# A change to a kernel

A Trainium2 kernel in raw Bass. Each change is traced through the code before it is run; then its result is given, and at the end why.

## The inputs

From the reference program:

~~~python
D_MODEL = 1024
BATCH = 1
SEQ = 1024
DEPTH = 1
DEC_BATCH = 1
DEC_SEQ = 256
PAST_LEN = 128
GRID_W = 64
WIN_H = 8
WIN_W = 16
NA_HEADS = 8
NA_HEAD_DIM = 64
D_NA = NA_HEADS * NA_HEAD_DIM
RWKV_HEADS = 8
RWKV_HEAD_DIM = 64
D_RWKV = RWKV_HEADS * RWKV_HEAD_DIM
DECAY_LORA = 64
ICLR_LORA = 64
GATE_LORA = 128
N_DIR = 2
D_FF = 4 * D_MODEL
N_BRANCH = 2
D_SHIFT = 3 * D_RWKV + N_DIR * DECAY_LORA + N_DIR * ICLR_LORA + GATE_LORA
D_IN = 3 * D_NA + D_SHIFT + N_BRANCH * D_MODEL
RMS_EPS = 1e-6
GN_EPS = 64e-5
kernel_name = 'hybrid_natten_rwkv7_encoder'
_drawn_inputs = setup_inputs
def setup_inputs(seed: int = 0) -> dict:
    key = jax.random.key(seed)
    ks = jax.random.split(key, 32)
    f32 = jnp.float32
    def nrm(k, shape, scale):
        return jax.random.normal(k, shape, f32) * scale
    return {
        'x_prompt': nrm(ks[0], (BATCH, SEQ, D_MODEL), 1.0),
        'x_sample': nrm(ks[1], (DEC_BATCH, DEC_SEQ, D_MODEL), 1.0),
        'w_in': nrm(ks[2], (DEPTH, D_MODEL, D_IN), D_MODEL ** -0.5),
        'b_gate': nrm(ks[3], (DEPTH, N_BRANCH * D_MODEL), 0.1),
        'rpb': nrm(ks[4], (DEPTH, NA_HEADS, 2 * WIN_H - 1, 2 * WIN_W - 1), 0.1),
        'mu_prev': jax.random.uniform(ks[5], (DEPTH, D_SHIFT), f32, 0.0, 0.5),
        'mu_next': jax.random.uniform(ks[6], (DEPTH, D_SHIFT), f32, 0.0, 0.5),
        'w0': jax.random.uniform(ks[7], (DEPTH, N_DIR, D_RWKV), f32, -6.0, -0.5),
        'w2': nrm(ks[8], (DEPTH, N_DIR, DECAY_LORA, D_RWKV), 0.1),
        'a0': nrm(ks[9], (DEPTH, N_DIR, D_RWKV), 0.1),
        'a2': nrm(ks[10], (DEPTH, N_DIR, ICLR_LORA, D_RWKV), 0.1),
        'g2': nrm(ks[11], (DEPTH, GATE_LORA, D_RWKV), GATE_LORA ** -0.5),
        'k_k': 0.85 + nrm(ks[12], (DEPTH, D_RWKV), 0.02),
        'k_a': 1.0 + nrm(ks[13], (DEPTH, D_RWKV), 0.02),
        'r_k': nrm(ks[14], (DEPTH, RWKV_HEADS, RWKV_HEAD_DIM), 0.1),
        'ln_w': 1.0 + nrm(ks[15], (DEPTH, D_RWKV), 0.02),
        'ln_b': nrm(ks[16], (DEPTH, D_RWKV), 0.02),
        'w_proj_a': nrm(ks[17], (DEPTH, D_NA, D_MODEL), D_NA ** -0.5),
        'w_proj_b': nrm(ks[18], (DEPTH, D_RWKV, D_MODEL), D_RWKV ** -0.5),
        'w_out': nrm(ks[19], (DEPTH, D_MODEL, D_MODEL), D_MODEL ** -0.5),
        'w_up': nrm(ks[20], (DEPTH, D_MODEL, D_FF), D_MODEL ** -0.5),
        'w_down': nrm(ks[21], (DEPTH, D_FF, D_MODEL), D_FF ** -0.5),
        'norm_pre_mix': 1.0 + nrm(ks[22], (DEPTH, D_MODEL), 0.02),
        'norm_post_mix': 1.0 + nrm(ks[23], (DEPTH, D_MODEL), 0.02),
        'norm_pre_ffn': 1.0 + nrm(ks[24], (DEPTH, D_MODEL), 0.02),
        'norm_post_ffn': 1.0 + nrm(ks[25], (DEPTH, D_MODEL), 0.02),
    }
def setup_inputs(seed=0):
    import zlib
    import numpy as np
    out = dict(_drawn_inputs(seed))
    spreads = {}
    factors = {'k_k': 10.674,
     'k_a': 3.349,
     'ln_w': 11.079,
     'ln_b': 12.224,
     'norm_post_mix': 10.631,
     'norm_pre_ffn': 39.087,
     'norm_post_ffn': 58.468,
     'rpb': 6.24}
    for name, (base, spread) in spreads.items():
        noise = np.random.default_rng([zlib.crc32(name.encode()), seed]).standard_normal(out[name].shape)
        drawn = base * np.exp(spread * noise) if base else spread * noise
        out[name] = __import__('jax').numpy.asarray(drawn.astype(out[name].dtype))
    for name, factor in factors.items():
        out[name] = (out[name] * factor).astype(out[name].dtype)
    return out
~~~

## The kernel

This version passes the check below. Parts that the changes do not touch are left out, as marked.

~~~python
import concourse.bass as bass
from concourse import mybir
from contextlib import ExitStack
import math
F32, F32R = mybir.dt.float32, mybir.dt.float32r
ACT = mybir.ActivationFunctionType
ALU = mybir.AluOpType
AX = mybir.AxisListType
P = 128
D = 1024
KD = D // P
TP, TS = 1024, 256
T = TP + TS
NT = T // P
GROUPS = ((0, 512), (512, 512), (1024, 256))
NG = len(GROUPS)
GRID_W = 64
WIN_H, WIN_W = 8, 16
HD = 64
CT = 4
D_SH = 1920
E_SH = D_SH // P
DFF = 4096
FG = 16
FT = DFF // P // FG
C = 64
NC = T // C
NC_P = TP // C
BT = 256
NB = T // BT
NB_P = TP // BT
GR = BT // C
# ... lines 33 to 35 left out
P_BANK, U_BANK, GRAM_BANK, TOK_BANK = 4, 5, 6, 7
LEVELS = 5
# ... lines 38 to 41 left out
PM_RK = 62
NPC = 9
PM_EPS = PM_RK + CT * NPC
PM_ZERO = PM_EPS + 3
PM_N = PM_ZERO + 1
(W0A, W0B, A0A, A0B, K_K, K_A, R_K, LN_W, LN_B, K_1A) = range(10)
CN_ID, CN_ONES, CN_MEAN = 0, 128, 256
CN_HEADS, CN_ROWS = 384, 416
CN_N = 544
# ... lines 51 to 54 left out
CS_N = CS_I + 2 * C
E_B0, E_G0 = 12, 27
E_WL, E_AL, E_GL = 12, 13, 14
def bcast(ap, n):
    return ap.to_broadcast([ap.shape[0], n])
def split_tiles(ctx, nc, name, shape):
    return [ctx.enter_context(nc.sbuf_tensor(f"{name}{part}", shape, mybir.dt.float32r))[
        tuple(slice(None) for _ in shape)] for part in ("h", "l")]
class Steps:
    def __init__(self, eng, sem, base=0):
        self.eng, self.sem, self.base, self.n = eng, sem, base, 0
    def mark(self, ins):
        self.n += 1
        ins.then_inc(self.sem, 1)
    def wait(self):
        self.eng.wait_ge(self.sem, self.base + self.n)
# ... lines 71 to 80 left out
def placed(nc, name, offset, shape, kind=F32):
    return nc.alloc_sbuf_tensor_at(name, shape, kind, offset=offset)[tuple(slice(None) for _ in shape)]
def carve(nc, regions):
    left = [list(r) for r in regions]
    def place(name, shape):
        size = -(-4 * math.prod(shape[1:]) // 32) * 32
        spot = next(r for r in left if r[1] - r[0] >= size)
# ... lines 88 to 94 stand in the diff
        def sem(n):
            sems.append(nc.alloc_semaphore("sc_" + n))
            return sems[-1]
        cs = sb("sc_cs", [P, CS_N])
# ... lines 99 to 103 left out
        place = lambda p: slice(32 * p, 32 * p + 2)
        full_piece = lambda p: slice(min(GROUPS[p][0], T - 512), min(GROUPS[p][0], T - 512) + 512)
        in_piece = lambda p: slice(512 - GROUPS[p][1], 512)
        placed = slice(0, 32 * NG)
# ... lines 108 to 114 stand in the diff
        AR = [sb(f"sc_ar{n}", [P, 4, 2, BT]) for n in range(2)]
# ... lines 116 to 122 stand in the diff
        VT = sb("sc_vt", [P, NC, C])
        GM = [sb(f"sc_gm{g}", [P, 2, 4, C]) for g in range(GR)]
        TK = [sb(f"sc_tk{g}", [P, 2, 2, C]) for g in range(GR)]
        XYS = [sb(f"sc_xy{h}", [P, HALF, 2, 2, C]) for h in range(2)]
# ... lines 127 to 129 left out
        S = [sb(f"sc_s{n}", [P, 2, C]) for n in range(2)]
        kept = sb("sc_kept", [P, 2, C])
        ps = ctx.enter_context(nc.psum_tensor("sc_ps", [P, 8, 512], F32))
# ... lines 133 to 148 left out
        lora_out = lambda n, u: ps[:, TOK_BANK if u else GRAM_BANK, n * BT:(n + 1) * BT]
        cs_in, lora_in, scaled = sem("cs_in"), [sem(f"lora_in{c}") for c in range(CT)], sem("scaled")
        z_ps, tw_ready, ta_ready, lw_ready, icl_ready, cum_ready = (
            sem("z_ps"), sem("tw"), sem("ta"), sem("lw"), sem("icl"), sem("cum"))
        neg_ready, exps_ready, prep_own, arr_ready, icl_used = (
            sem("neg"), sem("exps"), sem("prep_own"), sem("arr"), sem("icl_used"))
        first_b = sem("first_b")
# ... lines 156 to 162 left out
        sqk_ready, ss_ps, nrm_ready, rn_ready, rnb_ps, kk_ready = (
            sem("sqk"), sem("ss_ps"), sem("nrm"), sem("rn"), sem("rnb_ps"), sem("kk"))
# ... lines 165 to 167 left out
        rk_ready, rkk_ready, bonus_ps, bv_ready, t_ready, gate_ps, out_ready = (
            sem("rk"), sem("rkk"), sem("bonus_ps"), sem("bv"), sem("t"), sem("gate_ps"), sem("out"))
        ob_high, ob_low, wbh_done, wb_split = sem("obh"), sem("obl"), sem("wbh"), sem("wb")
        wb_in = [sem(f"wb_in{j}") for j in range(2)]
        block = ctx.enter_context(nc.Block())
        heads = (slice(0, HD), slice(HD, P))
# ... lines 174 to 195 left out
        def slot(q, u, g):
            ct, i = divmod(q, NB)
            at = i * GR + g
            near = min(at, NC - 1 - at)
            far = (at >= NC - 1 - at) == (u == 0)
            base = (0, 2 * GR, 4 * GR)[near // GR] if ct % 2 == 0 else (2 * GR, 0, 4 * GR)[near // GR]
# ... lines 202 to 205 left out
        def nth(q, l, g):
            return ((q * 2 + g // HALF) * LEVELS + l) * HALF + g % HALF + 1
        def side_step(t):
            return divmod(t // 2 - 1 if t % 2 == 0 else t // 2, NB)
        def turn_of(ct, p):
# ... lines 211 to 220 stand in the diff
        def _(pool):
            own = Steps(pool, prep_own)
            def prepare(q):
# ... lines 224 to 226 left out
                pool.wait_ge(icl_ready, q + 1)
                pool.wait_ge(cum_ready, 2 * q + 2)
                own.mark(nc.gpsimd.tensor_scalar(fac[:, :, :], icl[:, :, :], col(ct, K_A), k1a[:, ct:ct + 1],
# ... lines 230 to 236 stand in the diff
                pool.wait_ge(icl_used, q)
                kd = kds[ct % 2]
# ... lines 239 to 250 left out
                own.wait()
# ... lines 252 to 258 left out
                for u in range(2):
                    at = (i if u == 0 else NB - 1 - i) * BT
# ... lines 261 to 267 left out
                nc.gpsimd.tensor_tensor(r, both_blocks(raw_r, i), cum[:, :, :], ALU.mult).then_inc(arr_ready, 1)
            def prepare_first():
                r, b, k = (AR[0][:, n, :, :] for n in (1, 2, 3))
                pool.wait_ge(icl_ready, 1)
                own.mark(nc.gpsimd.tensor_scalar(fac[:, :, :], icl[:, :, :], col(0, K_A), k1a[:, 0:1],
                                                 ALU.mult, ALU.add))
                own.wait()
                own.mark(nc.gpsimd.tensor_tensor(k, fac[:, :, :], both_blocks(sT[:, CT, :], 0), ALU.mult))
                own.wait()
                own.mark(nc.gpsimd.tensor_copy(both_blocks(kds[0][:, :], 0), k))
# ... lines 278 to 287 stand in the diff
                                        ).then_inc(rkk_ready, 1)
            def plus_bonus(ct):
# ... lines 290 to 321 left out
            pool.wait_ge(ob_low, c + NG)
        @block.tensor
# ... lines 324 to 336 stand in the diff
            def gram_products(q, g):
                n = q * GR + g
                pe.wait_ge(arr_ready, q + 1)
# ... lines 340 to 457 left out
            def full(bank, lhsT, rhs, p, done):
                w = GROUPS[p][1]
                nc.tensor.matmul(ps[:, bank, 0:w], lhsT, rhs[:, piece(p)], start=True, stop=True
                                 ).then_inc(done, 1)
            def by_head(bank, sq, done):
                for p in range(NG):
                    last = nc.tensor.matmul(ps[32 * p:32 * p + 32, bank, :], by_heads, sq[:, full_piece(p)],
                                            start=True, stop=True)
                last.then_inc(done, 1)
            def back(bank, norm, p, done):
                w = GROUPS[p][1]
                nc.tensor.matmul(ps[:, bank, 0:w], by_row[place(p), :], norm[place(p), in_piece(p)], start=True, stop=True
                                 ).then_inc(done, 1)
# ... lines 471 to 473 left out
            def piece_out(ct, i, p, bank):
# ... lines 475 to 478 left out
                if i == 1:
                    pe.wait_ge(rkk_ready, ct)
                    full(bank, rk_ones[:, c, :], kds[c % 2], p, bonus_ps)
                if i == 2:
# ... lines 483 to 494 stand in the diff
                    return
                ct, i = side_step(t)
                if t % 2 == 0 and has_side(ct, i):
# ... lines 498 to 506 left out
                        taken(ct, i, 2)
                    if spot == 4:
# ... lines 509 to 540 stand in the diff
            flip(0, 1)
            for t in range(PAIRS + 1):
# ... lines 543 to 624 left out
            for p in range(NG):
                full(p, mean, y[c % 2], p, mean_ps)
            pe.wait_ge(sqy_ready, CT * NG)
            by_head(GRAM_BANK, sq, var_ps)
# ... lines 629 to 637 stand in the diff
                for p in range(NG):
                    at, w = part.start - in_piece(p).start, GROUPS[p][1]
                    if at >= 0:
                        last = nc.tensor.matmul(ps[:, p, at:at + 256], by_row[place(p), :], norms[1][place(p), part],
                                                start=True, stop=True)
# ... lines 643 to 649 stand in the diff
                ct = q // NB
# ... lines 651 to 654 left out
                elif q == 1:
                    act.wait_ge(arr_ready, 1)
                elif q:
                    act.wait_ge(icl_used, q - 1)
                for u in range(2):
                    last = nc.scalar.activation((icl if n else lw)[:, u, :], lora_out(n, u), ACT.Tanh, scale=0.5,
                                                bias=half_bias[:, ct, 2 * n + u:2 * n + u + 1])
# ... lines 662 to 671 left out
            def k_square(ct, p):
                nc.scalar.activation(sq[:, piece(p)], sT[:, ct + CT, piece(p)], ACT.Square, scale=col(ct, K_K)
                                     ).then_inc(sqk_ready, 1)
            def y_square(ct, p):
# ... lines 676 to 682 stand in the diff
                act.wait_ge(var_ps, ct + 1)
                nc.scalar.activation(norms[1][placed, :], ps[placed, bank, :], ACT.Sqrt, scale=1.0 / HD,
                                     bias=params[placed, PM_EPS + 1:PM_EPS + 2]).then_inc(std_ready, 1)
            def token_copy(q, g):
# ... lines 687 to 691 left out
                nc.scalar.activation(TK[g][:, :, :, :].rearrange("p u n t -> p u (n t)"), tok_out[:, :, 0:2 * C],
                                     ACT.Copy).then_inc(tok_ready, 1)
            def keep(q, g):
# ... lines 695 to 698 left out
                for u in range(2):
                    last = nc.scalar.activation(kept[:, u, :], S[n % 2][:, u, :], ACT.Copy,
                                                scale=edge[q % 2][:, g, u:u + 1])
                last.then_inc(kept_ready, 1)
            def flip_copy(q, h):
                act.wait_ge(flip_ps, q * GR + h * HALF + HALF)
                nc.scalar.activation(XYS[h][:, :, Y_AT, 1, :], flips_out, ACT.Copy).then_inc(flipped, 1)
            def level_copy(q, l, g):
                act.wait_ge(xy_ps, nth(q, l, g))
                if l < LEVELS - 1:
                    nc.scalar.activation(XY[g][:, :, :, :].rearrange("p n u t -> p n (u t)"), yx_out[g],
                                         ACT.Copy).then_inc(xy_ready, 1)
                else:
                    nc.scalar.activation(XY[g][:, Y_AT, :, :], y_out[g], ACT.Copy).then_inc(xy_ready, 1)
            def p_copy(q, g):
                act.wait_ge(p_ps, q * GR + g + 1)
                nc.scalar.activation(PT[g][:, :, :], p_out, ACT.Copy).then_inc(p_ready, 1)
# ... lines 716 to 724 stand in the diff
            decays(0, 0)
# ... lines 726 to 816 left out
        def _(dve):
# ... lines 818 to 822 left out
            def cumulate(q, u):
                way = slice(None) if u == 0 else slice(None, None, -1)
                dve.wait_ge(lw_ready, q + 1)
                if q:
                    dve.wait_ge(arr_ready, q)
# ... lines 828 to 847 left out
            def turn(q, g):
# ... lines 849 to 852 left out
            def state(q, g):
# ... lines 854 to 862 left out
                for u in range(2):
# ... lines 864 to 866 left out
                    else:
# ... lines 868 to 882 stand in the diff
            def normed_y(ct, p, bank):
# ... lines 884 to 888 left out
            def bonus_out(ct, p, bank):
                dve.wait_ge(bonus_ps, ct * NG + turn_of(ct, p) + 1)
                nc.vector.tensor_tensor(bv[:, piece(p)], sT[:, ct + 2 * CT, piece(p)],
                                        ps[:, bank, 0:GROUPS[p][1]], ALU.mult).then_inc(bv_ready, 1)
# ... lines 893 to 897 left out
            def gated(ct, p, bank):
                dve.wait_ge(t_ready, ct + 1)
                dve.wait_ge(gate_ps, ct * NG + turn_of(ct, p) + 1)
# ... lines 901 to 919 left out
            def norm_part(t, l):
                ct, i = divmod(t // 2, NB)
                if l == LEVELS - 1:
                    return
# ... lines 924 to 930 stand in the diff
                                        joins[:, l, :].rearrange("p (u t) -> p u t", u=2), ALU.mult
                                        ).then_inc(q_ready, 1)
            def collect(q, g):
                ct, i = divmod(q, NB)
                at = i * GR + g
# ... lines 936 to 945 left out
            def start_group(q, g):
                begin(q, g)
# ... lines 948 to 954 stand in the diff
                    at = (NB - 1) * BT * u
                    au, ku, cu = (by_chunk(ap) for ap in (a[:, u, :], kk[0][:, at:at + BT], cum[:, u, :]))
                    now, old = (slice(1, C), slice(0, C - 1)) if u == 0 else (slice(0, C - 1), slice(1, C))
                    edge_at = 0 if u == 0 else C - 1
                    nc.vector.tensor_tensor(au[:, :, now], ku[:, :, now], cu[:, :, old], ALU.mult)
# ... lines 960 to 978 stand in the diff
                                        ).then_inc(rk_ready, 1)
# ... lines 980 to 1048 left out
def front(nc, a, params, cn, ident, st, H, sT, bias, at_s, at_r, v_even, v_odd):
    E_QK, NDR, NX = 2 * CT, 2 * WIN_H - 1, 4
    with ExitStack() as ctx:
# ... lines 1052 to 1054 left out
        sem = lambda n: ctx.enter_context(nc.semaphore("fr_" + n))
# ... lines 1056 to 1066 left out
        w_raw = [in_r(f"wr{j}", at_w + (2 * j + 1) * D, [P, D]) for j in range(2)]
        cms = in_r("cm", at_w + 4 * D, [P, GRID_W])
        ps = ctx.enter_context(nc.psum_tensor("fr_ps", [P, 8, 512], F32))
# ... lines 1070 to 1072 left out
        x_in, w_in = [sem(f"x_in{j}") for j in range(NX)], [sem(f"w_in{j}") for j in range(2)]
        wv_in = [sem(f"wv_in{k}") for k in range(KD // 2)]
        sq_done, rms_ready, rstd_ready, xn_ready, turned, h_ready, high, low = (
            sem("sq"), sem("rms"), sem("rstd"), sem("xn"), sem("turned"), sem("h"), sem("high"), sem("low"))
# ... lines 1077 to 1265 left out
def attention(nc, params, w_in, bias, v_even, v_odd, ident, qk, oT, at_r, gate_w, gate_raw):
    ROWS = []
    for base, tokens in ((0, TP), (TP, TS)):
        rows = tokens // GRID_W
# ... lines 1270 to 1274 left out
    NB = 4
    assert NR % NB == 0
    NODD = (TP - GRID_W) // P
    heads = [slice(h * HD, (h + 1) * HD) for h in range(2)]
    with ExitStack() as ctx:
        zero = params[:, PM_ZERO:PM_ZERO + 1]
        put = lambda n, floats, shape: placed(nc, "at_" + n, at_r + 4 * (NODD * CT * P + floats), shape)
        sem = lambda n: ctx.enter_context(nc.semaphore("at_" + n))
# ... lines 1283 to 1297 left out
        def unit(n):
            return (n // NR,) + ROWS[n % NR]
# ... lines 1300 to 1312 left out
        def _(pool):
            PART, PARTS = D // 4, 4
# ... lines 1315 to 1400 left out
        def _(dve):
# ... lines 1402 to 1412 left out
            def inverse(n):
                b = n % NB
                dve.wait_ge(exped, n + 1)
                nc.vector.reciprocal(st[b][:, 3:4], st[b][:, 2:3]).then_inc(summed, 1)
# ... lines 1417 to 1426 left out
            for n in range(UNITS + 4):
                if n < UNITS:
                    biases(n)
                if 1 <= n <= UNITS:
                    inverse(n - 1)
                    normal(n - 1)
# ... lines 1433 to 1441 stand in the diff
        put = lambda n, floats, shape, kind=F32, base=at_r: placed(nc, "gp_" + n, base + 4 * floats, shape, kind)
        sem = lambda n: ctx.enter_context(nc.semaphore("gp_" + n))
        sga = put("sg", 0, [P, T])
        gm = [put(f"gm{j}", (1 + 2 * j) * T, [P, 2, T]) for j in range(2)]
        raw = [put(f"raw{j}", (1 + j) * T, [P, T]) for j in range(2)]
        acc = [put(f"acc{j}", (3 + j) * T, [P, T]) for j in range(2)]
        c0 = put("c0", 5 * T, [P, E_SH])
        ps = ctx.enter_context(nc.psum_tensor("gp_ps", [P, 8, 512], F32))
        o_raw = sT[:, 0:CT, :]
        o = [put(f"o{part}", slot * T, [P, CT, T], F32R, at_s) for part, slot in (("h", 3 * CT - 1), ("l", 0))]
        half = CT * P
# ... lines 1453 to 1456 left out
            sem("wa_in"), sem("high"), sem("split"), sem("oh"), sem("ol"), sem("wah"), sem("wal"))
        gemm, gated, merged = sem("gemm"), sem("gated"), sem("merged")
# ... lines 1459 to 1466 stand in the diff
            if n < E_G:
                return unit(n // 2, (n % 2 + 1) * NG)
            return unit(KD, (n - E_G + 1) * NG)
        @block.sync
        def _(sp):
            def load(n):
                if n >= NW:
                    sp.wait_ge(gemm, tile_end(n - NW))
                sp.dma_start(w_raw[n % NW], w_in[tile_of[n], :, :]).then_inc(w_ld[n % NW], 16)
            load(READY)
            with nc.allow_non_contiguous_dma(reason="half rows of the projection"):
                sp.dma_start(wa_raw, w_proj[:, :, 0:CT * P].rearrange("c p n -> p c n")).then_inc(wa_in, 16)
            for c in range(KD):
                for n in (2 * c + NW, 2 * c + NW + 1):
                    load(n)
                sp.wait_ge(gated, (c + 1) * 2 * NG)
                sp.wait_ge(merged, (c + 1) * NG)
# ... lines 1484 to 1491 stand in the diff
                high, low = w[n % NW]
                pool.wait_ge(w_ld[n % NW], (n // NW + (n % NW >= READY)) * 16)
                nc.gpsimd.tensor_tensor(high, w_raw[n % NW], zero_like(high, zero), ALU.add
                                        ).then_inc(high_done, 1)
                pool.wait_ge(high_done, n - READY + 1)
                nc.gpsimd.tensor_tensor(low, w_raw[n % NW], high.bitcast(F32), ALU.subtract
                                        ).then_inc(split, 1)
# ... lines 1499 to 1513 stand in the diff
                for g, (t0, tn) in enumerate(GROUPS):
                    b = bank_free(u0 + g)
# ... lines 1516 to 1519 left out
            def branch(c):
                pe.wait_ge(wal_done, c + 1)
                pe.wait_ge(ol_done, CT)
                for g, (t0, tn) in enumerate(GROUPS):
                    b = bank_free(unit(c, 2 * NG + g))
                    for k in range(CT):
                        last = products(nc, ps[:, b, 0:tn], [a[:, c, k * P:(k + 1) * P] for a in wa],
                                        [a[:, k, t0:t0 + tn] for a in o], k == 0, k == CT - 1)
                    last.then_inc(gemm, 1)
            for c in range(KD):
# ... lines 1530 to 1537 stand in the diff
                nc.scalar.activation(o[0][:, k, :], o_raw[:, k, :], ACT.Copy).then_inc(oh_done, 1)
            act.wait_ge(wa_in, 16)
            for c in range(KD):
                nc.scalar.activation(wa[0][:, c, :], wa_raw[:, c, :], ACT.Copy).then_inc(wah_done, 1)
            for c in range(KD):
                if c >= 2:
                    act.wait_ge(stored[c % 2], c // 2 * 16)
                for half in range(2):
                    for g, (t0, tn) in enumerate(GROUPS):
                        u = unit(c, half * NG + g)
                        act.wait_ge(gemm, u + 1)
                        if half == 0 and c:
# ... lines 1550 to 1556 stand in the diff
                if i >= 2:
                    act.wait_ge(shifted, i - 1)
# ... lines 1559 to 1570 stand in the diff
            for k in range(CT):
                dve.wait_ge(oh_done, k + 1)
# ... lines 1573 to 1578 left out
            nc.vector.tensor_tensor(c0[:, :], params[:, PM_MUP:PM_MUP + E_SH],
                                    params[:, PM_MUN:PM_MUN + E_SH], ALU.add).then_inc(c0_ready, 1)
            dve.wait_ge(c0_ready, 1)
            nc.vector.tensor_scalar(c0[:, :], c0[:, :], -1.0, 1.0, ALU.mult, ALU.add).then_inc(c0_ready, 1)
            for c in range(KD):
                if c >= 2:
                    dve.wait_ge(stored[c % 2], c // 2 * 16)
                for g, (t0, tn) in enumerate(GROUPS):
# ... lines 1587 to 1593 stand in the diff
            for i, e in enumerate(ORDER):
                j = i % 2
                for region, (lo, hi) in enumerate(((0, TP), (TP, T))):
                    n = 2 * i + region + 1
                    dve.wait_ge(raw_ready, i * NG + NG - 1 + region)
# ... lines 1599 to 1605 left out
                    nc.vector.scalar_tensor_tensor(
# ... lines 1607 to 1612 stand in the diff
    with ExitStack() as ctx:
        zero = params[:, PM_ZERO:PM_ZERO + 1]
        sem = lambda n: ctx.enter_context(nc.semaphore("ff_" + n))
        ps = ctx.enter_context(nc.psum_tensor("ff_ps", [P, 8, 512], F32))
# ... lines 1617 to 1634 left out
        w_raw = wu_raw + wd_raw
# ... lines 1636 to 1639 left out
        sq = [in_r(f"sq{j}", 2 * FT * T + (2 + j) * 512, [P, 512]) for j in range(2)]
# ... lines 1641 to 1643 left out
        wbh_done, wb_split, woh_done, wo_split = sem("wbh"), sem("wb"), sem("woh"), sem("wo")
# ... lines 1645 to 1663 left out
        NU, ND, NW = FT * NG, NT * 2, 2 * FT
# ... lines 1665 to 1972 left out
            def inverse(n):
                s = st[:, n, :]
                dve.wait_ge(rms, n + 1)
                nc.vector.reciprocal(s[:, 8:9], s[:, 7:8]).then_inc(inv, 1)
# ... lines 1977 to 2017 left out
def encoder(nc, a, out):
    dram = lambda n, s: nc.dram_tensor(n, s, F32).ap()
    x1_dram, gm_dram = dram("x1_dram", [T, D]), dram("gm_dram", [KD, P, 2, T])
    with ExitStack() as ctx:
        sb = lambda n, s: ctx.enter_context(nc.sbuf_tensor(n, s, F32))
        params, cn, st = sb("params", [P, PM_N]), sb("cn", [P, CN_N]), sb("stats", [P, NT, 9])
        ident, ones, mean, by_row = (cn[:, c:c + P] for c in (CN_ID, CN_ONES, CN_MEAN, CN_ROWS))
        by_heads = cn[:, CN_HEADS:CN_HEADS + 32]
        at_h = -(-nc.sbuf_base // 32) * 32
        at_s = at_h + 2 * KD * T * 4
        at_r = at_s + E_SH * T * 4
        at_wb = at_r + KD * D * 4
        at_end = nc.sbuf_usable_end // 32 * 32
        H = split_tiles(ctx, nc, "h", [P, KD, T])
        sT = sb("sT", [P, E_SH, T])
        half = CT * P
        wb = [[placed(nc, f"wb{j}{part}", at_wb + (2 * j + n) * half * 4, [P, half], F32R)
               for n, part in enumerate("hl")] for j in range(4)]
        wb_raw = [placed(nc, f"wbr{j}", at_wb + (2 * j + 1) * half * 4, [P, half]) for j in range(4)]
        ob = [placed(nc, f"ob{part}", at_s + slot * T * 4, [P, CT, T], F32R) for part, slot in (("h", CT), ("l", 0))]
        qk = sT[:, 0:2 * CT, :]
        bias = sT[:, 2 * CT:2 * CT + 3, :].rearrange("p n t -> p (n t)").rearrange("p (n k) -> p n k", n=CT)
        v_even = placed(nc, "v_even", at_s + (2 * CT + 3) * T * 4, [P, NT, half])
        v_odd = placed(nc, "v_odd", at_r, [P, (TP - GRID_W) // P, half])
        at_gw = [at_end - 2 * D * 4, at_end - 4 * D * 4, at_r + (5 * T + 16) * 4]
        gate_w = [[placed(nc, f"gw{j}{part}", at + n * D * 4, [P, D], F32R) for n, part in enumerate("hl")]
                  for j, at in enumerate(at_gw)]
# ... lines 2045 to 2054 stand in the diff
    eye = np.eye(P, dtype=np.float32)
    heads = np.kron(np.eye(2, dtype=np.float32), np.ones((HD, HD), np.float32))
    by_heads, by_row = np.zeros((P, 32), np.float32), np.zeros((P, P), np.float32)
# ... lines 2058 to 2066 left out
    before = [s < t, s > t]
# ... lines 2068 to 2076 left out
    cs = np.tile(np.concatenate(parts, axis=1), (2, 1)).astype(np.float32)
# ... lines 2078 to 2088 left out
    rows = lambda w: np.ascontiguousarray(
        w.reshape(w.shape[0] // P, P, w.shape[1]).transpose(1, 0, 2))
    w_in = a["w_in"][0]
# ... lines 2092 to 2095 left out
    params = np.concatenate([col(a["mu_prev"][0]), col(a["mu_next"][0]), col(a["b_gate"][0]),
                             col(a["norm_pre_mix"][0]), col(a["norm_pre_ffn"][0]), per_pair, eps], axis=1)
    w2, a2, g2 = (a[n][0].reshape(P, CT, P).transpose(1, 0, 2) for n in ("w2", "a2", "g2"))
    lora = np.zeros((CT, P, 5, P), np.float32)
    for d in range(2):
        half = slice(d * HD, (d + 1) * HD)
# ... lines 2102 to 2108 left out
    cn, cs, cm = host_constants()
# ... lines 2110 to 2132 left out
~~~

## The check

Each version is built for the chip and then run in the instruction-level simulator with its race detector on. The run must end, and the outputs must be finite and agree with the reference within bounds. A version can fail by a data race, a semaphore race, a deadlock, NaN or inf, wrong values, a read of memory that it has not written, or a refusal by the build. The simulator fills memory that was never written with NaN and refuses most reads of bytes that still belong to an earlier tile. The race detector takes semaphore waits and drains, with what follows from them, as order. Queue order serves between TensorE's matmuls and transposes, except in the row-tile case below; on another engine it does not order a compute instruction's write after an earlier compute instruction's read, whatever the distance. It also counts as data races, when nothing orders them, two engines on one PSUM bank and 32-partition quadrant, reads included; two matmuls from different row tiles of one tiling mode into one bank and quadrant; and two Pool instructions in which different Q7 cores both read or both write the same 16 partitions, the cores being counted from each operand's start partition. A wait on an engine's compute instruction covers its earlier compute instructions. Most reads of SBUF or PSUM bytes last written under another tensor's name are refused, padding included.

## Change 1, to the kernel above

~~~diff
--- before.py
+++ after.py
@@ -88,7 +88,8 @@
         spot[0] += size
         return nc.alloc_sbuf_tensor_at(name, shape, F32, offset=spot[0] - size)
     return place
-def scan_mixer(nc, lora, params, cn_scan, w_proj, ident, ones, mean, by_heads, by_row, sT, ob, regions, wb, wb_raw):
+def scan_mixer(nc, lora, params, cn_scan, w_proj, ident, ones, mean, by_heads, by_row, sT, ob, regions, wb, wb_raw,
+               first_kk, first_wl):
     with ExitStack() as ctx:
         sb = carve(nc, regions)
         sems = []
@@ -108,7 +109,8 @@
         PARTS = 512 // C
         EXTRA = (3, P_BANK, U_BANK)
         GATE_BANK = (TOK_BANK, GRAM_BANK, 3)
-        wl = sb("sc_lora", [P, CT, 5, P])
+        later_wl = sb("sc_lora", [P, CT - 1, 5, P])
+        wl = [first_wl] + [later_wl[:, c, :, :] for c in range(CT - 1)]
         k1a, half_bias = sb("sc_k1a", [P, CT]), sb("sc_hb", [P, CT, 4])
         rk_ones = sb("sc_rk", [P, CT, P])
         norms = [sb(f"sc_n{n}", [P, 512]) for n in range(2)]
@@ -116,7 +118,7 @@
         edge = [sb(f"sc_edge{n}", [P, GR, 2]) for n in range(2)]
         lw, cum, neg, icl, fac = (sb(f"sc_{n}", [P, 2, BT]) for n in ("lw", "cum", "neg", "icl", "fac"))
         by_chunk = lambda ap: ap.rearrange("p (n t) -> p n t", t=C)
-        kk = [sb(f"sc_kk{n}", [P, T]) for n in range(2)]
+        kk = [first_kk, sb("sc_kk1", [P, T])]
         kds = [sb(f"sc_kds{n}", [P, T]) for n in range(2)]
         y = [sb(f"sc_y{n}", [P, T]) for n in range(2)]
         sq, bv = (sb(f"sc_{n}", [P, T]) for n in ("sq", "bv"))
@@ -211,10 +213,9 @@
             return p if ct == CT - 1 else (0, 2, 1)[p]
         @block.sync
         def _(sp):
-            for ct in range(CT):
-                sp.dma_start(wl[:, ct, :, :], lora[ct, :, :, :]).then_inc(lora_in[ct], 16)
-                if ct == 0:
-                    sp.dma_start(cs[:, :], cn_scan).then_inc(cs_in, 16)
+            sp.dma_start(cs[:, :], cn_scan).then_inc(cs_in, 16)
+            for ct in range(1, CT):
+                sp.dma_start(wl[ct], lora[ct, :, :, :]).then_inc(lora_in[ct], 16)
             for j in range(2):
                 sp.dma_start(wb_raw[j], w_proj[j, :, CT * P:2 * CT * P]).then_inc(wb_in[j], 16)
         @block.gpsimd
@@ -230,7 +231,8 @@
                                                  ALU.mult, ALU.add))
                 if q >= 2:
                     pool.wait_ge(tok_ps, (q - 1) * GR)
-                pool.wait_ge(kk_ready, (ct + 1) * NG)
+                if ct:
+                    pool.wait_ge(kk_ready, ct * NG)
                 own.mark(nc.gpsimd.tensor_tensor(b, both_blocks(kk[ct % 2][:, :], i), icl[:, :, :], ALU.mult))
                 own.wait()
                 nc.gpsimd.tensor_tensor(k, fac[:, :, :], both_blocks(raw_k, i), ALU.mult).then_inc(icl_used, 1)
@@ -278,10 +280,8 @@
                 pool.wait_ge(exps_ready, 1)
                 nc.gpsimd.tensor_tensor(r, both_blocks(sT[:, 0, :], 0), cum[:, :, :], ALU.mult)
                 own.wait()
-                own.mark(nc.gpsimd.tensor_tensor(k, k, neg[:, :, :], ALU.mult))
-                nc.gpsimd.tensor_copy(edge[0][:, :, 0], cum[:, 0, C - 1:BT:C])
-                pool.wait_ge(first_b, 2)
-                nc.gpsimd.tensor_copy(edge[0][:, :, 1], cum[:, 1, BT - C::-C]).then_inc(arr_ready, 1)
+                nc.gpsimd.tensor_tensor(k, k, neg[:, :, :], ALU.mult).then_inc(arr_ready, 1)
+                pool.wait_ge(first_b, 3)
             def bonus_in(ct):
                 pool.wait_ge(arr_ready, (ct + 1) * NB)
                 nc.gpsimd.tensor_tensor(kds[ct % 2][:, :], sT[:, ct, :], kds[ct % 2][:, :], ALU.mult
@@ -324,13 +324,14 @@
         def _(pe):
             def lora_products(q):
                 ct, i = divmod(q, NB)
-                pe.wait_ge(lora_in[ct], 16)
+                if ct:
+                    pe.wait_ge(lora_in[ct], 16)
                 if q:
                     pe.wait_ge(ta_ready, q)
                 for n, slab in enumerate((E_WL, E_AL)):
                     for u in range(2):
                         at = (i if u == 0 else NB - 1 - i) * BT
-                        last = nc.tensor.matmul(lora_out(n, u), wl[heads[u], ct, 2 * n + u, :],
+                        last = nc.tensor.matmul(lora_out(n, u), wl[ct][heads[u], 2 * n + u, :],
                                                 sT[heads[u], slab, at:at + BT],
                                                 start=True, stop=True)
                 last.then_inc(z_ps, 1)
@@ -483,12 +484,12 @@
                     pe.wait_ge(rs_ready, ct * PARTS)
                     back(bank, norms[1], p, rsb_ps)
                 if i == 3:
-                    pe.wait_ge(rn_ready, (ct + 2) * PARTS)
+                    pe.wait_ge(rn_ready, (ct + 1) * PARTS)
                     back(bank, norms[0], p, rnb_ps)
                 if i == 4:
-                    full(bank, wl[:, c, 4, :], sT[:, E_GL, :], p, gate_ps)
+                    full(bank, wl[c][:, 4, :], sT[:, E_GL, :], p, gate_ps)
             def taken(ct, i, n):
-                base = (ct + 1 if i == 3 else ct - 1) * NG
+                base = (ct if i == 3 else ct - 1) * NG
                 pe.wait_ge(done_of[i], base + n)
             def side(t, spot):
                 if t < 1:
@@ -509,32 +510,26 @@
                         taken(ct, i, 3)
                 if t % 2 and i == 0 and ct + 1 < CT:
                     if spot == 5:
-                        pe.wait_ge(sqk_ready, (ct + 2) * NG)
+                        pe.wait_ge(sqk_ready, (ct + 1) * NG)
                         by_head(TOK_BANK, sq, ss_ps)
                     if spot == 4:
-                        pe.wait_ge(nrm_ready, ct + 2)
+                        pe.wait_ge(nrm_ready, ct + 1)
                 if t % 2 and i == 1 and ct > 0:
                     if spot == 2:
                         pe.wait_ge(sqy_ready, ct * NG)
                         by_head(GRAM_BANK, sq, var_ps)
                     if spot == 3:
                         pe.wait_ge(std_ready, ct)
-            pe.wait_ge(sqk_ready, NG)
-            by_head(3, sq, ss_ps)
             lora_products(0)
-            pe.wait_ge(rn_ready, PARTS)
             pe.wait_ge(cs_in, 16)
-            for p in range(NG):
-                back(p, norms[0], p, rnb_ps)
-            pe.wait_ge(nrm_ready, 1)
             pe.wait_ge(ta_ready, 1)
+            pe.wait_ge(first_b, 3)
             for g in range(HALF):
                 gram_products(0, g)
                 by_token(0, g)
             pe.wait_ge(masked, HALF)
             pe.wait_ge(tok_ready, HALF)
             lora_products(1)
-            pe.wait_ge(kk_ready, NG)
             pe.wait_ge(rk_ready, CT)
             pe.wait_ge(ta_ready, 2)
             flip(0, 0)
@@ -629,9 +624,9 @@
             pe.wait_ge(rkk_ready, CT)
             for p in range(NG):
                 full(EXTRA[p], rk_ones[:, c, :], kds[c % 2], p, bonus_ps)
-            full(GATE_BANK[0], wl[:, c, 4, :], sT[:, E_GL, :], 0, gate_ps)
+            full(GATE_BANK[0], wl[c][:, 4, :], sT[:, E_GL, :], 0, gate_ps)
             pe.wait_ge(std_ready, CT)
-            full(GATE_BANK[1], wl[:, c, 4, :], sT[:, E_GL, :], 1, gate_ps)
+            full(GATE_BANK[1], wl[c][:, 4, :], sT[:, E_GL, :], 1, gate_ps)
             for n in range(2):
                 pe.wait_ge(rs_ready, c * PARTS + (n + 1) * PARTS // 2)
                 part = slice(n * 256, (n + 1) * 256)
@@ -643,7 +638,7 @@
                         if n:
                             last.then_inc(rsb_ps, 1)
             pe.wait_ge(bv_ready, c * NG + 1)
-            full(GATE_BANK[2], wl[:, c, 4, :], sT[:, E_GL, :], 2, gate_ps)
+            full(GATE_BANK[2], wl[c][:, 4, :], sT[:, E_GL, :], 2, gate_ps)
         @block.scalar
         def _(act):
             def lora_tanh(q, n):
@@ -676,7 +671,7 @@
                 act.wait_ge(yc_ready, ct * NG + turn_of(ct, p) + 1)
                 nc.scalar.activation(sq[:, piece(p)], y[ct % 2][:, piece(p)], ACT.Square).then_inc(sqy_ready, 1)
             def k_norm(ct, bank):
-                act.wait_ge(ss_ps, ct + 1)
+                act.wait_ge(ss_ps, ct)
                 nc.scalar.activation(norms[0][placed, :], ps[placed, bank, :], ACT.Sqrt,
                                      bias=params[placed, PM_EPS + 2:PM_EPS + 3]).then_inc(nrm_ready, 1)
             def y_std(ct, bank):
@@ -716,9 +711,6 @@
             def u_copy(q, g):
                 act.wait_ge(u_ps, q * GR + g + 1)
                 nc.scalar.activation(UT[g][:, :, :], u_out, ACT.Copy).then_inc(u_ready, 1)
-            for p in range(NG):
-                k_square(0, p)
-            k_norm(0, 3)
             act.wait_ge(scaled, 2)
             lora_tanh(0, 0)
             lora_tanh(0, 1)
@@ -868,15 +860,12 @@
                         last = nc.vector.scalar_tensor_tensor(out, s_out[:, u, :], by, kept[:, u, :],
                                                               ALU.mult, ALU.add)
                 last.then_inc(s_ready, 1)
-            def inverse(ready, turn, norm, done):
-                dve.wait_ge(ready, turn + 1)
-                nc.vector.reciprocal(norm[placed, :], norm[placed, :]).then_inc(done, PARTS)
             def inverse_part(ready, turn, norm, done, k):
                 dve.wait_ge(ready, turn + 1)
                 part = slice(k * C, (k + 1) * C)
                 nc.vector.reciprocal(norm[placed, part], norm[placed, part]).then_inc(done, 1)
             def unit_k(ct, p, bank):
-                dve.wait_ge(rnb_ps, ct * NG + (p if ct == 0 else (0, 2, 1)[p]) + 1)
+                dve.wait_ge(rnb_ps, (ct - 1) * NG + (0, 2, 1)[p] + 1)
                 nc.vector.scalar_tensor_tensor(kk[ct % 2][:, piece(p)], sT[:, ct + CT, piece(p)], col(ct, K_K),
                                                ps[:, bank, 0:GROUPS[p][1]], ALU.mult, ALU.mult
                                                ).then_inc(kk_ready, 1)
@@ -924,7 +913,7 @@
                 if i == 2 and ct > 0:
                     inverse_part(std_ready, ct - 1, norms[1], rs_ready, t % 2 * (LEVELS - 1) + l)
                 if i == 3 and ct + 1 < CT:
-                    inverse_part(nrm_ready, ct + 1, norms[0], rn_ready, t % 2 * (LEVELS - 1) + l)
+                    inverse_part(nrm_ready, ct, norms[0], rn_ready, t % 2 * (LEVELS - 1) + l)
             def join(q, l, g):
                 dve.wait_ge(q_ps, nth(q, l, g))
                 nc.vector.tensor_tensor(Q1[g][:, :, :], q_out[g],
@@ -948,7 +937,6 @@
                 turn(q, g)
             def first_arrays():
                 a, b = (AR[0][:, n, :, :] for n in (0, 2))
-                dve.wait_ge(kk_ready, NG)
                 nc.vector.tensor_tensor(b, both_blocks(kk[0][:, :], 0), icl[:, :, :], ALU.mult).then_inc(first_b, 1)
                 dve.wait_ge(exps_ready, 1)
                 for u in range(2):
@@ -960,19 +948,18 @@
                     nc.vector.tensor_copy(au[:, :, edge_at], ku[:, :, edge_at])
                 dve.wait_ge(first_b, 1)
                 nc.vector.tensor_tensor(b, b, neg[:, :, :], ALU.mult).then_inc(first_b, 1)
+                nc.vector.tensor_copy(edge[0][:, :, 0], cum[:, 0, C - 1:BT:C])
+                nc.vector.tensor_copy(edge[0][:, :, 1], cum[:, 1, BT - C::-C]).then_inc(first_b, 1)
             per_pair = params[:, PM_RK:PM_RK + CT * NPC].rearrange("p (c n) -> p c n", n=NPC)
             nc.vector.tensor_scalar(half_bias[:, :, :], per_pair[:, :, 0:4], 0.5, None, ALU.mult
                                     ).then_inc(scaled, 1)
             nc.vector.tensor_scalar(k1a[:, :], per_pair[:, :, K_A], -1.0, 1.0, ALU.mult, ALU.add
                                     ).then_inc(scaled, 1)
-            inverse(nrm_ready, 0, norms[0], rn_ready)
             half(0, 0)
             dve.wait_ge(cs_in, 16)
             cumulate(0, 0)
             cumulate(0, 1)
             half(0, 1)
-            for p in range(NG):
-                unit_k(0, p, p)
             first_arrays()
             for ct in range(CT):
                 nc.vector.tensor_scalar(rk_ones[:, ct, :], ones, col(ct, R_K), None, ALU.mult
@@ -1433,9 +1420,11 @@
                 if n >= 4:
                     out_rows(n - 4)
             dve.wait_ge(o_ready, UNITS)
-def gates_and_shifted(nc, w_in, w_proj, params, H, sT, at_s, at_r, w, w_raw, gm_dram):
+def gates_and_shifted(nc, w_in, w_proj, lora, params, by_heads, by_row, H, sT, at_s, at_r, w, w_raw, gm_dram, kk,
+                      wl):
     E_G, NW, READY = 2 * KD, len(w), 2
-    ORDER = [E_WL, E_AL, E_GL] + list(range(E_WL))
+    ORDER = [E_WL, E_AL, E_GL, CT] + [e for e in range(E_WL) if e != CT]
+    K_AT = ORDER.index(CT)
     tile_of = [n // 2 + n % 2 * KD + E_G0 for n in range(E_G)] + [e + E_B0 for e in ORDER]
     with ExitStack() as ctx:
         zero = params[:, PM_ZERO:PM_ZERO + 1]
@@ -1459,8 +1448,16 @@
         raw_ready, c0_ready, own_scaled, prev_added, shifted, lora_done = (
             sem("raw"), sem("c0"), sem("own"), sem("prev"), sem("shifted"), sem("lora"))
         stored = [sem(f"stored{j}") for j in range(2)]
+        lora_in, k_squared, k_summed, k_root, k_inverse, k_spread, k_unit = (
+            sem("lora_in"), sem("k_squared"), sem("k_summed"), sem("k_root"), sem("k_inverse"), sem("k_spread"),
+            sem("k_unit"))
+        k_sq, k_norm = sT[:, 2 * CT + 3, :], sT[0:32 * NG, 2 * CT + 2, 0:512]
+        k_col = params[:, PM_RK + K_K:PM_RK + K_K + 1]
+        K_BANK = 7
         block = ctx.enter_context(nc.Block())
         UN = 3 * NG
+        def bank(u):
+            return u % 8 if u < UN * KD else (u - UN * KD) % K_BANK
         def unit(c, r):
             return c * UN + r
         def tile_end(n):
@@ -1484,8 +1481,11 @@
                 sp.dma_start(gm_dram[c, :, :, :], gm[c % 2][:, :, :]).then_inc(stored[c % 2], 16)
             for n in range(E_G + NW, E_G + E_SH):
                 load(n)
+            sp.wait_ge(shifted, E_SH - 1)
+            sp.dma_start(wl, lora[0, :, :, :]).then_inc(lora_in, 16)
             for j in range(2):
                 sp.wait_ge(stored[j], KD // 2 * 16)
+            sp.wait_ge(lora_in, 16)
         @block.gpsimd
         def _(pool):
             for n in range(READY, E_G + E_SH):
@@ -1499,15 +1499,16 @@
         @block.tensor
         def _(pe):
             def bank_free(u):
-                if u >= 8:
-                    c, r = divmod(u - 8, UN)
+                before = [v for v in range(u) if bank(v) == bank(u)]
+                if before:
+                    c, r = divmod(before[-1], UN)
                     if c >= KD:
-                        pe.wait_ge(raw_ready, u - 8 - unit(KD, 0) + 1)
+                        pe.wait_ge(raw_ready, before[-1] - unit(KD, 0) + 1)
                     elif r < 2 * NG:
                         pe.wait_ge(gated, c * 2 * NG + r + 1)
                     else:
                         pe.wait_ge(merged, c * NG + r - 2 * NG + 1)
-                return u % 8
+                return bank(u)
             def project(n, u0):
                 if n >= READY:
                     pe.wait_ge(split, n - READY + 1)
@@ -1530,8 +1531,28 @@
                 project(2 * c, unit(c, 0))
                 project(2 * c + 1, unit(c, NG))
                 branch(c)
+            def k_sums():
+                pe.wait_ge(k_squared, 1)
+                pe.wait_ge(merged, KD * NG)
+                for p, (t0, tn) in enumerate(GROUPS):
+                    at = min(t0, T - 512)
+                    last = nc.tensor.matmul(ps[32 * p:32 * p + 32, K_BANK, :], by_heads, k_sq[:, at:at + 512],
+                                            start=True, stop=True)
+                last.then_inc(k_summed, 1)
+            def k_back(p):
+                tn = GROUPS[p][1]
+                pe.wait_ge(k_inverse, 1)
+                if p:
+                    pe.wait_ge(k_unit, p)
+                rows = slice(32 * p, 32 * p + 2)
+                nc.tensor.matmul(ps[:, K_BANK, 0:tn], by_row[rows, :], k_norm[rows, 512 - tn:512],
+                                 start=True, stop=True).then_inc(k_spread, 1)
             for i in range(E_SH):
                 project(E_G + i, unit(KD, i * NG))
+                if i == K_AT + 3:
+                    k_sums()
+                if K_AT + 6 <= i < K_AT + 6 + NG:
+                    k_back(i - K_AT - 6)
         @block.scalar
         def _(act):
             for k in range(CT):
@@ -1550,7 +1571,7 @@
                             act.wait_ge(merged, (c - 1) * NG + g + 1)
                         out = gm[c % 2][:, 1, t0:t0 + tn] if half else sga[:, t0:t0 + tn]
                         at = PM_BG + half * KD + c
-                        nc.scalar.activation(out, ps[:, u % 8, 0:tn], ACT.Sigmoid, bias=params[:, at:at + 1]
+                        nc.scalar.activation(out, ps[:, bank(u), 0:tn], ACT.Sigmoid, bias=params[:, at:at + 1]
                                              ).then_inc(gated, 1)
             act.wait_ge(stored[0], KD // 2 * 16)
             for i in range(E_SH):
@@ -1559,12 +1580,20 @@
                 for g, (t0, tn) in enumerate(GROUPS):
                     u = unit(KD, i * NG + g)
                     act.wait_ge(gemm, u + 1)
-                    nc.scalar.activation(raw[i % 2][:, t0:t0 + tn], ps[:, u % 8, 0:tn], ACT.Copy
+                    nc.scalar.activation(raw[i % 2][:, t0:t0 + tn], ps[:, bank(u), 0:tn], ACT.Copy
                                          ).then_inc(raw_ready, 1)
                 if i == 4:
                     act.wait_ge(shifted, 3)
                     nc.scalar.activation(sT[:, E_GL, :], sT[:, E_GL, :], ACT.Sigmoid).then_inc(lora_done, 1)
                     nc.scalar.activation(sT[:, E_WL, :], sT[:, E_WL, :], ACT.Tanh).then_inc(lora_done, 1)
+                if i == K_AT + 2:
+                    act.wait_ge(shifted, K_AT + 1)
+                    nc.scalar.activation(k_sq, sT[:, CT, :], ACT.Square, scale=k_col).then_inc(k_squared, 1)
+                if i == K_AT + 4:
+                    act.wait_ge(k_summed, 1)
+                    nc.scalar.activation(k_norm, ps[0:32 * NG, K_BANK, :], ACT.Sqrt,
+                                         bias=params[0:32 * NG, PM_EPS + 2:PM_EPS + 3]).then_inc(k_root, 1)
+            nc.scalar.preload_act_table(ACT.Tanh)
             act.wait_ge(lora_done, 2)
         @block.vector
         def _(dve):
@@ -1587,7 +1616,7 @@
                     u = unit(c, 2 * NG + g)
                     dve.wait_ge(gemm, u + 1)
                     dve.wait_ge(gated, c * 2 * NG + g + 1)
-                    nc.vector.tensor_tensor(gm[c % 2][:, 0, t0:t0 + tn], sga[:, t0:t0 + tn], ps[:, u % 8, 0:tn],
+                    nc.vector.tensor_tensor(gm[c % 2][:, 0, t0:t0 + tn], sga[:, t0:t0 + tn], ps[:, bank(u), 0:tn],
                                             ALU.mult).then_inc(merged, 1)
             dve.wait_ge(c0_ready, 2)
             dve.wait_ge(stored[1], KD // 2 * 16)
@@ -1607,6 +1636,15 @@
                         sT[:, e, lo:hi - 1], raw[j][:, lo + 1:hi], params[:, PM_MUN + e:PM_MUN + e + 1],
                         acc[j][:, lo:hi - 1], ALU.mult, ALU.add)
                 nc.vector.tensor_copy(sT[:, e, TP - 1:T:TS], acc[j][:, TP - 1:T:TS]).then_inc(shifted, 1)
+                if i == K_AT + 5:
+                    dve.wait_ge(k_root, 1)
+                    nc.vector.reciprocal(k_norm, k_norm).then_inc(k_inverse, 1)
+                if K_AT + 6 <= i < K_AT + 6 + NG:
+                    p = i - K_AT - 6
+                    t0, tn = GROUPS[p]
+                    dve.wait_ge(k_spread, p + 1)
+                    nc.vector.scalar_tensor_tensor(kk[:, t0:t0 + tn], sT[:, CT, t0:t0 + tn], k_col,
+                                                   ps[:, K_BANK, 0:tn], ALU.mult, ALU.mult).then_inc(k_unit, 1)
             dve.wait_ge(shifted, E_SH)
 def merge_and_feed_forward(nc, a, params, ident, st, H, ob, wb, wb_raw, at_h, at_s, at_r, gm_dram, x1_dram, out):
     w_proj, w_out, gains, w_up, w_down = (a[n] for n in ("w_proj", "w_out", "gains", "w_up", "w_down"))
@@ -2045,10 +2083,14 @@
         gate_raw = [placed(nc, f"gwr{j}", at + D * 4, [P, D]) for j, at in enumerate(at_gw)]
         front(nc, a, params, cn, ident, st, H, sT, bias, at_s, at_r, v_even, v_odd)
         attention(nc, params, a["w_in"], bias, v_even, v_odd, ident, qk, sT[:, 0:CT, :], at_r, gate_w, gate_raw)
-        gates_and_shifted(nc, a["w_in"], a["w_proj"], params, H, sT, at_s, at_r, gate_w, gate_raw, gm_dram)
-        regions = [(at_h, at_s), (at_r, at_wb), (at_wb + 4 * half * 4, at_end)]
+        at_wl = at_r + 2 * T * 4
+        first_kk = placed(nc, "first_kk", at_r, [P, T])
+        first_wl = placed(nc, "first_wl", at_wl, [P, 5, P])
+        gates_and_shifted(nc, a["w_in"], a["w_proj"], a["lora"], params, by_heads, by_row, H, sT, at_s, at_r, gate_w,
+                          gate_raw, gm_dram, first_kk, first_wl)
+        regions = [(at_h, at_s), (at_r + T * 4, at_wl), (at_wl + 5 * P * 4, at_wb), (at_wb + 4 * half * 4, at_end)]
         scan_mixer(nc, a["lora"], params, a["cs"], a["w_proj"], ident, ones, mean, by_heads, by_row, sT,
-                   ob, regions, wb, wb_raw)
+                   ob, regions, wb, wb_raw, first_kk, first_wl)
         merge_and_feed_forward(nc, a, params, ident, st, H, ob, wb, wb_raw, at_h, at_s, at_r, gm_dram, x1_dram, out)
 def host_constants():
     import numpy as np
~~~

### Trace

1. Inventory, in diff order.
- `scan_mixer` takes `first_kk` and `first_wl`. `wl` becomes a list: `first_wl` plus three slices of `later_wl` [P,3,5,P]. `kk[0]` is `first_kk`.
- SP loads `cs`, then lora 1..3.
- Pool `prepare` waits on `kk_ready` only for ct > 0, with `ct * NG`.
- `prepare_first` puts `arr_ready` on the k product, drops its edge copies and waits `first_b` 3.
- PE: new `wl` indexing, `rn_ready`, `taken`, `sqk_ready` and `nrm_ready` counts down by one turn, opening norm work removed, `first_b` 3 wait added.
- ACT: `k_norm` waits `ct`; the turn-0 squares and root are removed.
- DVE: `inverse` removed, `unit_k` recounted, the turn-0 `unit_k` calls and the wait `kk_ready, NG` removed, edge copies added.
- `gates_and_shifted`: new ORDER, bank 7 reserved as `K_BANK`, scratch in sT slabs 10 and 11, a DMA of lora 0, a K norm pipeline over seven semaphores, a table preload.
- `encoder`: placements at `at_r` and `at_r + 2T`, regions split.

2. Shifted counts. For ct=0 the PE waits `sqk_ready` 3, which the three squares of turn 1 give. `by_head` raises `ss_ps` to 1 and `k_norm(1)` waits 1. `inverse_part(nrm_ready, 0, ...)` waits 1. Eight parts raise `rn_ready` to 8, matching `(ct + 1) * PARTS`. `unit_k(1)` waits `rnb_ps` 1, 3, 2, and Pool at ct=1 waits `kk_ready` 3. At ct=2 the numbers are 6, 2, 2, 16 and 6. The printed counts agree.

3. Banks in the gate phase. UN=9, so bank 7's last ordinary user is u=71 (c=7, r=8), whose read raises `merged` to 24. u=72..78 take banks 0..6, with predecessors 64..70; u=72 waits `gated` 44 and u=78 waits `merged` 23. u=79 returns to bank 0 and waits `raw_ready` 1. `k_sums` waits `merged, KD * NG` = 24, which frees bank 7.

4. Does the bank 7 pipeline collide or lock? K_AT=3. ACT squares slab 4 after tile 5 (`shifted` 4), and PE sums after tile 6. ACT takes the root after tile 7, DVE inverts after tile 8, and PE spreads after tiles 9, 10, 11. Each stage waits only on work at or before its own tile, so no cycle forms. `k_back(0)` follows ACT's read through `k_root`, then `k_inverse`. `k_back(1)` uses another row tile (partition 32) in the same bank, but `k_unit` 1 separates the two, and `k_unit` 2 separates the third.

5. Scratch slabs. High o begins at slot 11. Its branch matmuls precede the later gemm counts that ACT waits on before writing `k_sq`. Slab 10 is rewritten at i=13, and DVE waited `k_spread` 3 at i=11, after PE's last read. Slab 11 is rewritten at i=14, after `k_root`, which follows `k_summed`. Partition ranges 0:96 and two-row operands starting at 0/32/64 are legal starts. The piece starts 0, 512, 768 match columns `512 - tn:512`.

6. New placements. `first_kk` lies on `sga`, whose last DVE read raises `merged` to 24. PE waits that before `k_summed`, and DVE's first kk write waits `k_spread`, so the write is ordered. `first_wl`, 2560 bytes, lies inside `raw[1]`. Its last tile is i=13 and SP waits `shifted` 14. SP also waits the full 16 of `lora_in` before the block ends. Both keep their name into the scan. The split regions remove 7680 bytes while the scan's allocations shrink by 5120+2560=7680. The hidden allocations prevent forming the total or the packing.

7. `preload_act_table(ACT.Tanh)` touches no tensor. The Trainium skill does not describe this builder call.

8. `arr_ready` no longer implies `first_b`. Who relied on that? PE now waits `first_b` 3 before the gram products, so a, b and the edges are complete. `lora_tanh(1)` overwrites icl behind `arr_ready` 1 alone in the printed lines, while DVE's b product reads icl. The `z_ps` wait it needs before reading PSUM is in left-out lines. `lora_products(1)` is issued after PE passed `first_b` 3, so such a wait would order it. DVE's new edge copies read cum; its rewrite in `cumulate(1, u)` waits `lw_ready` 2, which depends on that second lora product. Pool's `own` count stays consistent, since the unmarked product does not advance `own.n`.

9. Removed DVE block. The old order was `half(0, 1)`, three `unit_k` calls, then `dve.wait_ge(kk_ready, NG)`, then b = kk * icl. `kk_ready` was raised by DVE instructions issued after `half(0, 1)`, so waiting for 3 also covered that earlier instruction. The new order is:
`half(0, 1)`
`first_arrays()` with `tensor_tensor(b, both_blocks(kk[0]...), icl[:, :, :], ALU.mult)`.
Nothing printed lies between them.

10. Does `half(0, 1)` write icl on DVE? Its body is left out. ACT's `lora_tanh(0, 1)` stores tanh of half the argument in icl, and a sigmoid still needs halving and adding. PE waits `ta_ready` for the tanh, while Pool waits a different `icl_ready` for the finished value. The matching n index and `half` on DVE point to `half(0, 1)` rewriting icl and raising `icl_ready`. In the same way, `cumulate` waits `lw_ready` itself at its start, which suggests `half` does not end in its own wait.

11. Could another wait cover this read? `exps_ready` comes after b. `cs_in` and `cumulate`'s `lw_ready` come before `half(0, 1)`. The `first_b` wait comes after. The VectorE page of the Trainium skill says the drain between operations does not make a same-engine read-after-write safe. The neighbouring code agrees: `dve.wait_ge(first_b, 1)` stands before b is read back. The kk side of the removed wait is covered by the previous block; the icl side is not.

12. Remaining neighbours. The a products read cum after `exps_ready` 1, which follows the cumulation. The edge copies do too. `b * neg` has its wait.

13. Weighing. The norm pipeline, recounts and placements close. The icl read on DVE right after `half(0, 1)` lost the only visible wait that ordered it after that write, and queue order on DVE does not serve. It would arise on every schedule. The doubt is the hidden body of `half`, which could contain its own wait. The forecast is a data race on `icl` in `first_arrays`, ahead of any effect on values.

Verdict before the run: it fails with a data race (chance of passing: 20 in 100).

### Result

The version failed with a data race.

~~~text
RaceCondition: Single-core race (core 0)
READ(sc_icl_7751) without proper synchronization with prior op WRITE(sc_icl_7751) which is DVE instruction #592, but this READ is only synchronized with DVE instructions through #589.
Prior Instruction I-21120 : DVE TensorScalarPtr wait:S[sc_ta]>=1 out=[dt.float32@sc_icl_7751_set:[[512, 128], [1, 512]]] in=[dt.float32@sc_icl_7751_set:[[512, 128], [1, 512]], 0.5, 0.5] op0=AluOpType.mult reverse0=False op1=AluOpType.add reverse1=False apply_transpose=False is_tensor_scalar_addr=False is_scalar_tensor_tensor=False is_tensor_tensor_scan=False negate_second_output=False  update:S[sc_icl]++1
Current Instruction I-21121 : DVE TensorTensor out=[dt.float32@sc_ar0_7744_set+1024:[[2048, 128], [1, 512]]] in=[dt.float32@first_kk_4245_set:[[1280, 128], [1024, 2], [1, 256]], dt.float32@sc_icl_7751_set:[[512, 128], [1, 512]]] op=AluOpType.mult  update:S[sc_first_b]++1
~~~

## Trying a fix

Steps 9 to 11 found this fault: instruction I-21121, the b product raising `first_b`, reads `sc_icl` with DVE covered only through #589, while #592, raising `sc_icl`, writes it. A wait for `icl_ready` 1 directly before the product supplies the order.

~~~diff
--- before.py
+++ after.py
@@ -938,4 +938,5 @@
             def first_arrays():
                 a, b = (AR[0][:, n, :, :] for n in (0, 2))
+                dve.wait_ge(icl_ready, 1)
                 nc.vector.tensor_tensor(b, both_blocks(kk[0][:, :], 0), icl[:, :, :], ALU.mult).then_inc(first_b, 1)
                 dve.wait_ge(exps_ready, 1)
~~~

The message shows #592 raising `sc_icl`, so `icl_ready` 1 covers that write before b is formed. The writer precedes the wait on DVE and needs only `ta_ready` 1, so no cycle arises, and any later increment follows the wait. Risk remains in left-out waits: `lora_tanh(1)` and the rewrite of `cum` rely on the second lora product, which PE issues after `first_b` 3. That chain makes a hidden second race unlikely. Chance of passing: 83 in 100.

The patched version passed the check.

The run confirms that the wait orders the icl write before the b product, and that nothing else the check tests then fails; the patched version was not run on a chip. The patch cures the fault and gives up no part of the change, only the chance that the two instructions run on without a wait between them. The forecast's "needs only `ta_ready` 1" is false: `dve.wait_ge(cs_in, 16)` and the `lw_ready` wait in `cumulate` stand ahead of `half(0, 1)` on DVE.

## Why change 1 failed

The deciding rule is the check's stated one: on DVE only semaphore waits and drains, with what follows from them, give order. Before the change, `dve.wait_ge(kk_ready, NG)` protected these lines, because a wait on later DVE instructions also covers the earlier icl write.

On a chip the effect is unclear. The VectorE page says its pipeline drain does not make a same-engine read-after-write safe, but its measured stale reads are a `[P,1]` scalar and the tail of a tile. This read streams 512 columns from the start, a case the page does not measure (not run).

The trace in hindsight. Steps 9 to 11 decided it. Step 10 rested on the left-out body of `half`; the message confirms the in-place DVE write. Step 13's doubt, that `half` might hold its own closing wait, is settled too.

Step 1 is false in "a K norm pipeline over seven semaphores": six serve it (`k_squared`, `k_summed`, `k_root`, `k_inverse`, `k_spread`, `k_unit`); the seventh, `lora_in`, belongs to the DMA.

Steps 6, 7 and 8 left open the hidden packing, the table preload and the hidden `z_ps` wait. The patched version keeps these lines and passed, so the check raises nothing there.

To carry over. When a change deletes a wait on a semaphore that an engine's compute instruction raises, list that instruction's accesses and those of the same engine's earlier compute instructions, since the wait covered them all. Then check that each later conflicting access is still ordered after them by another wait, by a drain or by what follows from these; among compute instructions queue order serves only between TensorE's matmuls and transposes, except for two matmuls from different row tiles of one tiling mode into one bank and quadrant.
